# A change to a kernel

A Trainium2 kernel in raw Bass. Each change is traced through the code before it is run; then its result is given, and at the end why.

## The inputs

From the reference program:

~~~python
D_MODEL = 2048
BATCH = 1
SEQ = 256
DEPTH = 1
PLE_DIM = 256
EPS = 1e-6
GM_CHUNK = 128
GM_GROUP_DIM = 128
GM_GROUPS = D_MODEL // 256
GM_WIDTH = GM_GROUPS * GM_GROUP_DIM
DN_HEAD_DIM = 128
DN_HEADS = D_MODEL // DN_HEAD_DIM
DN_WIDTH = DN_HEADS * DN_HEAD_DIM
DN_CONV = 4
DN_CHUNK = 64
D_FF = ((-(-(8 * D_MODEL) // 3) + 255) // 256) * 256
IN_SIZES = (2 * GM_WIDTH, 3 * DN_WIDTH, DN_WIDTH, DN_HEADS, DN_HEADS, 2 * D_MODEL)
IN_WIDTH = sum(IN_SIZES)
IN_SPLIT_POINTS = tuple(int(c) for c in np.cumsum(IN_SIZES)[:-1])
kernel_name = "hybrid_gmlp_gated_deltanet_block"
~~~

The reference program's inputs, by name, type and shape:

~~~text
x: float32 [1, 256, 2048]
p: float32 [1, 1, 256, 256]
norm_mix: float32 [1, 2048]
w_in: float32 [1, 2048, 14368]
gm_v_norm: float32 [1, 1024]
gm_w_s: float32 [1, 8, 128, 128]
gm_b_s: float32 [1, 8, 128]
dn_conv_w: float32 [1, 4, 6144]
dn_a_log: float32 [1, 16]
dn_dt_bias: float32 [1, 16]
dn_out_norm: float32 [1, 128]
w_branch_a: float32 [1, 1024, 2048]
w_branch_b: float32 [1, 2048, 2048]
w_out: float32 [1, 2048, 2048]
norm_ffn: float32 [1, 2048]
w_gate_up: float32 [1, 2048, 11264]
w_down: float32 [1, 5632, 2048]
ple_norm: float32 [1, 2048]
w_ple_gate: float32 [1, 2048, 2048]
w_ple_proj: float32 [1, 256, 2048]
norm_final: float32 [2048]
~~~

## The kernel

This version passes the check below. Parts that the changes do not touch are left out, as marked.

~~~python
import itertools
import numpy as np
import concourse.bass as bass
from concourse import mybir
F32 = mybir.dt.float32
F32R = mybir.dt.float32r
ACT = mybir.ActivationFunctionType
ALU = mybir.AluOpType
ds = bass.ds
P = 128
SEQ = 256
D = 2048
TILES = SEQ // P
KD = D // P
HEADS = 16
GROUP = 4
NGROUPS = HEADS // GROUP
GM = 1024
GMT = GM // P
FF = 5632
KF = FF // P
PLE = 256
COLS = 256
WIDE = 512
HALF_K = 4
WIDE_K = 2
# ... lines 27 to 30 left out
BIG = 1e30
HID = D // P // HALF_K
HGM = GM // P // HALF_K
# ... lines 34 to 39 stand in the diff
BLK_U, BLK_V, BLK_Q, BLK_K, BLK_DV, BLK_Z, BLK_GA, BLK_GB = 0, 2, 4, 8, 12, 16, 20, 24
C_MIX, C_FFN, C_PLE, C_GMV, C_DNO, C_CONV = 0, 16, 32, 48, 56, 57
NCOL = C_CONV + 4 * 48
# ... lines 43 to 50 stand in the diff
    H0[_name], PER[_name], U0[_name] = _h, _per, (tuple(_u), _uses)
    _h += _n * _per
    _u = [_u[0] + _n * _uses[0], _u[1] + _n * _uses[1]]
# ... lines 54 to 56 left out
for _name, _n, _low in (("qkvz", 8 * NGROUPS, 7 * NGROUPS), ("u", 4, 4), ("ffn", 2 * FB, 2 * FB)):
    E0[_name], L0[_name] = _e, _l
    _e, _l = _e + _n, _l + _low
def half_of(phase, i, n):
    return H0[phase] + PER[phase] * i + n
# ... lines 62 to 68 stand in the diff
    cursor = [(nc.sbuf_base + 63) // 64 * 64]
    def at(name, shape, dt, offset=None):
        size = int(np.prod(shape[1:])) * 4
# ... lines 72 to 75 left out
    def sem(name):
        return nc.alloc_semaphore(name)
# ... lines 78 to 80 left out
    xT = at("xT", [P, KD, SEQ], F32)
    ax = at("ax", [P, KD, 2, SEQ], F32R)
    ahi, alo = ax[:, :, 0], ax[:, :, 1]
    region = cursor[0]
    cursor[0] += 2 * KF * SEQ * 4
    def shared(name, shape, dt, kib):
        return at(name, shape, dt, offset=region + int(kib * 1024))
# ... lines 88 to 103 left out
    diag = shared("diag", [P, 8, 32], F32, 73)
    vnew = shared("vnew", [P, 8, P], F32, 74)
    p32 = shared("p32", [P, 8, 32], F32, 78)
# ... lines 107 to 118 stand in the diff
    g1 = shared("g1", [48, SEQ], F32, 71)
    g2 = shared("g2", [48, SEQ], F32, 72)
    mask_m = shared("mask_m", [P, P], F32, 85)
    mask_q = shared("mask_q", [P, P], F32, 85.5)
    bg = shared("bg", [80, SEQ], F32, 86)
    ident = shared("ident", [P, P], F32, 87)
    ya = shared("ya", [P, GMT, 2, SEQ], F32R, 72)
    yahi, yalo = ya[:, :, 0], ya[:, :, 1]
    yb = shared("yb", [P, KD, 2, SEQ], F32R, 40)
    ybhi, yblo = yb[:, :, 0], yb[:, :, 1]
    mx = shared("mx", [P, KD, 2, SEQ], F32R, 0)
    mhi, mlo = mx[:, :, 0], mx[:, :, 1]
# ... lines 131 to 140 stand in the diff
    hv = at("hv", [48, 3], F32)
    tok = at("tok", [P, 5, TILES, HEADS], F32)
    length = at("length", [P, 3, 8], F32)
# ... lines 144 to 152 left out
    sqsum = at("sqsum", [P, 2, SEQ], F32)
# ... lines 154 to 157 left out
    mixed = squares
# ... lines 159 to 162 left out
    acc = [nc.alloc_psum_tensor(f"acc{n}", [P, 2, WIDE], F32) for n in range(2)]
    ps = [nc.alloc_psum_tensor(f"ps{n}", [P, 2, WIDE], F32) for n in range(2)]
    psf = [x[:].rearrange("p a n -> p (a n)") for x in ps]
    def heads(flat, width):
        return flat.rearrange("p (h n) -> p h n", n=width)
    accv = [a[:].rearrange("p m (q n) -> p m q n", q=2) for a in acc]
    spare = [x[:].rearrange("p m (q n) -> p m q n", q=2) for x in ps]
    psv = [heads(x, SEQ) for x in psf]
    psq = [heads(x, P) for x in psf]
    raw_in = [sem(f"raw_in{n}") for n in range(RING)]
    hi_done, lo_done, half_used = sem("hi_done"), sem("lo_done"), sem("half_used")
    acc_read = [sem(f"acc_read{n}") for n in range(2)]
    cols_in, x_in, ba_in, gm_in, gm_bias_in = (sem("cols_in"), [sem(f"x_in{n}") for n in range(5)], sem("ba_in"), sem("gm_in"),
                                                sem("gm_bias_in"))
    x_again = sem("x_again")
    pool_step, waits_carried = sem("pool_step"), sem("waits_carried")
    consts_made, wba_split = sem("consts_made"), sem("wba_split")
    sq_added, sq_summed, mean_inv, r_done = sem("sq_added"), sem("sq_summed"), sem("mean_inv"), sem("r_done")
# ... lines 181 to 184 left out
    low_taken, part_summed, pw_low = sem("low_taken"), sem("part_summed"), sem("pw_low")
    pre_done, conv_mac, conv_done, conv_silu = sem("pre_done"), sem("conv_mac"), sem("conv_done"), sem("conv_silu")
# ... lines 187 to 199 left out
    o_squared, o_scaled, diagT_in, eye_made, diag_turned = sem("o_squared"), sem("o_scaled"), sem("diagT_in"), sem("eye_made"), sem("diag_turned")
    gm_masked, v_gelu, v_mean, v_root, v_normed = sem("gm_masked"), sem("v_gelu"), sem("v_mean"), sem("v_root"), sem("v_normed")
    u_scaled, u_gelu, sv_out, sv_biased, ya_dve, ya_hi, ya_lo = (sem("u_scaled"), sem("u_gelu"), sem("sv_out"), sem("sv_biased"),
# ... lines 203 to 216 stand in the diff
    OUT_DVE, OUT_ACT, OUT_POOL, OUT_LAST = slice(0, 704), slice(704, 1536), slice(1536, 1792), slice(1792, D)
    def out_rows(m, part):
        return out_d[m * P:(m + 1) * P, part]
    def load_half(sp, src, row, h, n):
        if not (isinstance(h, int) and h < RING):
            sp.wait_ge(lo_done, h - RING + 1)
        sp.dma_start(raw[:, n % RING], src[ds(row, P), :].rearrange("p (k n) -> p k n", k=HALF_K)).then_inc(raw_in[n % RING], 16)
    def split_hi(act, phase, i, n):
# ... lines 225 to 227 left out
        act.wait_ge(raw_in[s], i * (16 * PER[phase] // RING) + 16 * (H0[phase] // RING + (n + LEAD) // RING + 1))
        if not (isinstance(h, int) and h < RING):
            act.wait_ge(half_used, h - RING + 1)
        nc.scalar.activation(whi[:, s], raw[:, s], ACT.Copy).then_inc(hi_done, 1)
    def split_lo(dve, phase, i, n):
# ... lines 233 to 236 left out
        nc.vector.tensor_tensor(wlo[:, s], raw[:, s], whi[:, s].bitcast(F32), ALU.subtract).then_inc(lo_done, 1)
# ... lines 238 to 245 left out
    def use_half(pe, phase, i, n, buf, first, last, h, x, rows=False, into=acc, low_first=False):
        s = n % RING
        if rows:
            pe.wait_ge(hi_done, half_of(phase, i, n) + 1)
# ... lines 250 to 254 left out
            pe.wait_ge(lo_done, half_of(phase, i, n) + 1)
# ... lines 256 to 259 left out
        else:
            def high(begin, end):
                pe.wait_ge(hi_done, half_of(phase, i, n) + 1)
# ... lines 263 to 307 left out
    def acc_free(pe, phase, i, buf, n):
        u = use_of(phase, i, buf, n)
        if not (isinstance(u, int) and u == 0):
            pe.wait_ge(acc_read[buf], u)
    def acc_full(eng, phase, i, end):
        eng.wait_ge(half_used, half_of(phase, i, end))
# ... lines 314 to 321 left out
    def carry_wait(eng):
        eng.sem_inc(waits_carried, 1)
    def bc(ap, n):
        return ap.unsqueeze(2).to_broadcast([ap.shape[0], ap.shape[1], n])
    def over(r, n):
        return r.unsqueeze(1).to_broadcast([r.shape[0], n, r.shape[1]])
    def piece(ap, j):
        return ap[:, 2 * j:2 * j + 2]
    def tiles(ap, blk):
        return ap[:, ds(2 * blk, 2)]
    X_PARTS = (slice(0, 2), slice(2, 4), slice(4, 8), slice(8, 12), slice(12, 16))
    with nc.Block() as block:
        @block.sync
        def _(sp):
            for c, part in enumerate(X_PARTS):
                sp.dma_start(xT[:, part], xT_d[:, part]).then_inc(x_in[c], 16)
                if c < RING:
                    load_half(sp, win, (BLK_V * HWIDE + c) * P, c, c)
            sp.dma_start(wba_sb[:], wba).then_inc(ba_in, 16)
            sp.dma_start(hv[32:48, 0:2], hv_d).then_inc(ba_in, 16)
# ... lines 342 to 346 left out
            with sp.Fori(0, NGROUPS) as g:
                w_in_block("qkvz", g, BLK_K + g, 0)
                w_in_block("qkvz", g, BLK_Q + g, HWIDE)
                w_in_block("qkvz", g, BLK_DV + g, 2 * HWIDE)
                w_in_block("qkvz", g, BLK_Z + g, 3 * HWIDE)
            w_in_block("u", 0, BLK_U, 0)
            w_in_block("u", 0, BLK_U + 1, HWIDE)
            with sp.Fori(0, MB) as i:
                for w, row, halves, n0 in ((win, BLK_GA * HWIDE, HWIDE, 0), (win, BLK_GB * HWIDE, HWIDE, HWIDE),
# ... lines 356 to 364 stand in the diff
                        for n in range(HID):
# ... lines 366 to 373 stand in the diff
                load_half(sp, wpg, n * P, half_of("ple", 0, n), n)
            for m in range(TILES):
                sp.wait_ge(out_dve, 2 * m + 1)
                sp.dma_start(out_rows(m, OUT_DVE), xtok[:, m, OUT_DVE]).then_inc(stored, 16)
                sp.wait_ge(out_dve, 2 * m + 2)
                sp.wait_ge(out_pool, m + 1)
                last = slice(OUT_POOL.start, OUT_LAST.stop)
                sp.dma_start(out_rows(m, last), xtok[:, m, last]).then_inc(stored, 16)
            sp.wait_ge(stored, 16 * 3 * TILES)
        @block.gpsimd
        def _(pool):
            g = nc.gpsimd
            def chain(ins, value):
                ins.then_inc(pool_step, 1)
                pool.wait_ge(pool_step, value)
            g.memset(ones[:], 1.0).then_inc(consts_made, 1)
            chain(g.memset(ident[:], 0.0), 1)
            g.affine_select(out=ident[:], in_=ident[:], compare_op=ALU.not_equal, fill=1.0, base=0,
                            pattern=[[-1, P]], channel_multiplier=1).then_inc(consts_made, 1)
            chain(g.memset(mask_m[:], 0.0), 2)
            g.affine_select(out=mask_m[:], in_=mask_m[:], compare_op=ALU.is_gt, fill=BIG, base=0,
                            pattern=[[-1, P]], channel_multiplier=1).then_inc(consts_made, 1)
            chain(g.memset(mask_q[:], 0.0), 3)
            g.affine_select(out=mask_q[:], in_=mask_q[:], compare_op=ALU.is_ge, fill=-BIG, base=0,
                            pattern=[[1, P]], channel_multiplier=-1).then_inc(consts_made, 1)
# ... lines 399 to 409 left out
            for q in range(8):
                pool.wait_ge(x0_sq, q + 1)
                g.tensor_tensor(sqsum[:], sqsum[:], piece(t[1], q % 2), ALU.add).then_inc(sq_added, 1)
# ... lines 413 to 434 left out
            def keep_k(n):
                pool.wait_ge(conv_silu, n)
                carry_wait(pool)
                g.tensor_copy(kend[:], conv[1][:, :, P:SEQ]).then_inc(k_kept, 1)
            keep_k(1)
            v0 = 4
# ... lines 441 to 445 left out
                pool.wait_ge(delta_out, 5 * d + 3)
                keep_k(2 * d + 3)
                square_o(d)
# ... lines 449 to 454 stand in the diff
            pool.dma_start(praw, pT_d).then_inc(p_in, 16)
            square_o(NGROUPS - 1)
            pool.wait_ge(delta_out, 5 * NGROUPS - 1)
            pool.dma_start(gmb[:].rearrange("p g n -> p (g n)"), gmb_d.to_broadcast([P, GM])).then_inc(gm_bias_in, 16)
            pool.wait_ge(gm_in, 16)
# ... lines 460 to 480 stand in the diff
                    pool.wait_ge(ff_silu, 2 * i + j + 1)
                    g.tensor_tensor(piece(t[1], j), piece(t[0], j), over(R[:], 2), ALU.mult).then_inc(ff_gate, 1)
# ... lines 483 to 491 stand in the diff
                    pool.wait_ge(ple_sq, 2 * u + m + 1)
                    x = xtok[:, m, c:c + w]
# ... lines 494 to 500 left out
        def _(pe):
            mm = nc.tensor.matmul
            def gemm(phase, i, n0, halves, buf, use, x, rows=False, after=None, h0=0):
                acc_free(pe, phase, i, buf, use)
                for n in range(halves):
                    use_half(pe, phase, i, n0 + n, buf, n == 0, n == halves - 1, h0 + n, x, rows)
                    if after and n in after:
                        after[n]()
            def gemm_pairs(phase, i, n0, halves, buf, use, x):
                acc_free(pe, phase, i, buf, use)
                for n in range(0, halves - 1, 2):
                    use_pair(pe, phase, i, n0 + n, buf, n == 0, n + 2 == halves, n, x, low_now())
                if halves % 2:
                    use_half(pe, phase, i, n0 + halves - 1, buf, False, True, halves - 1, x, low_first=low_now())
# ... lines 515 to 524 left out
            def r_columns():
                pe.wait_ge(r_done, 1)
# ... lines 527 to 676 left out
            def group(g, d):
                for p in range(8):
                    after = {n: (lambda fs: lambda: [f() for f in fs])(fs) for n, fs in stages(d, g, p * HID, HID).items()}
# ... lines 680 to 683 left out
            gemm("v", 0, 0, HWIDE, 0, 0, ax, rows=True,
                 after={0: x_part(1), 1: x_part(2), 3: x_part(3), 5: x_part(4)})
# ... lines 686 to 689 left out
            def spatial():
                pe.wait_ge(v_normed, TILES)
                pe.wait_ge(gm_masked, 1)
                pe.wait_ge(delta_act, 3 * NGROUPS)
                for x in (4, 5, 6, 7, 0, 1, 2, 3):
                    if x == 0:
                        pe.wait_ge(ps_free, NGROUPS + 1)
# ... lines 697 to 699 left out
            def last_steps(n0, width):
                return {n: (lambda fs: lambda: [f() for f in fs])(fs) for n, fs in stages(NGROUPS - 1, None, n0, width).items()}
            for p in range(4):
                gemm("u", 0, p * HID, HID, p % 2, p // 2, ax, after=last_steps(p * HID, HID))
            def operand_ready(done, last):
                return lambda: pe.wait_ge(done, last)
            def turn_mix(blk):
# ... lines 707 to 713 stand in the diff
                gemm("mix", i, HWIDE, HWIDE, 1, 0, ax, rows=True)
                if ready_a:
                    pe.wait_ge(ya_lo, 1)
                gemm("mix", i, 2 * HWIDE, HGMW, 0, 1, ya, rows=True, after=ready_a)
                if ready_b:
                    pe.wait_ge(yb_lo, 1)
# ... lines 720 to 757 stand in the diff
                    k = k0 + kt
                    xh, xl = ax[:, k, 0, m * P:(m + 1) * P], ax[:, k, 1, m * P:(m + 1) * P]
                    o = acc[buf][:, m, 0:COLS]
                    mm(o, xh, whi[:, s, kt], start=begin and kt == 0, stop=False, skip_group_check=True)
# ... lines 762 to 780 stand in the diff
                    acc_free(pe, "proj", 0, n, 0)
                    use_half(pe, "proj", 0, n, n, True, True, 0, px, rows=True)
# ... lines 783 to 792 stand in the diff
            acc_free(pe, "ple", 0, 1, 1)
            for n in range(HID):
                pe.wait_ge(lo_done, half_of("ple", 0, n0 + n) + 1)
# ... lines 796 to 800 left out
            for m in range(TILES):
                for n in range(HID):
                    pe.wait_ge(lo_done, half_of("ple", 0, n0 + n) + 1)
# ... lines 804 to 806 left out
        def _(act):
            f = nc.scalar.activation
            def split(phase, i, a, b):
                for n in range(a, b):
                    split_hi(act, phase, i, n)
            def root(n):
                act.wait_ge(mean_inv, 2 * n + 2)
                f(R[:], Rt[:], ACT.Sqrt).then_inc(r_done, 1)
            def low_part(phase, i, end, buf, dst):
                acc_full(act, phase, i, end)
                f(dst, accv[buf][:, :, 1], ACT.Copy).then_inc(low_taken, 1)
            def pre_part(p, g):
                if not (isinstance(g, int) and g == 0 and p < 2):
                    act.wait_ge(conv_done, 12 * g + 4 * (p // 2 - 1) + 2 * (p % 2 + 1))
                low_part("qkvz", g, (p + 1) * HID, p % 2, piece(pre, p % 2)[:, :, 4:])
            def z_part(g):
# ... lines 823 to 826 left out
                f(zt[:, 0], acc[0][:, 0], ACT.Copy).then_inc(low_taken, 1)
# ... lines 828 to 832 left out
            def silu_z(g):
                act.wait_ge(part_summed, 8 * g + 8)
                carry_wait(act)
                for m in range(TILES):
                    f(zt[:, m], zt[:, m], ACT.Silu, scale=rcol[:, m:m + 1]).then_inc(z_silu, 1)
            def norm_o(d):
                act.wait_ge(o_turned, d + 1)
                f(oT[:, ds(GROUP * d, GROUP)], psv[0], ACT.Copy, scale=cols[:, C_DNO:C_DNO + 1]).then_inc(ps_free, 1)
# ... lines 841 to 892 left out
            def copy_p32(d):
# ... lines 894 to 897 left out
                for a in range(2):
                    part = slice(32 * a, 32 * a + 32)
# ... lines 900 to 1028 left out
            def yb_high(d):
# ... lines 1030 to 1032 left out
                f(ybhi[:, 4 * d:4 * d + 4], oT[:, 4 * d:4 * d + 4], ACT.Copy).then_inc(yb_hi, 1)
            def u_part(b):
                act.wait_ge(q_meaned, NGROUPS)
                act.wait_ge(gram_q_out, NGROUPS)
                low_part("u", 0, (b + 1) * HID, b % 2, piece(t[0], b % 2))
            def ya_high(j):
                act.wait_ge(ya_dve, j + 1)
                f(yahi[:, 4 * j:4 * j + 4], ytmp[:, 4 * j:4 * j + 4], ACT.Copy).then_inc(ya_hi, 1)
            for n in range(PER["u"]):
# ... lines 1042 to 1052 left out
                if n == 9:
                    act.wait_ge(p_in, 16)
                    f(phi, praw, ACT.Copy).then_inc(p_hi, 1)
            def mix_high(blk):
                act.wait_ge(mix_turned, blk + 1)
                f(mhi[:, ds(4 * blk, 4)], psv[0], ACT.Copy).then_inc(mix_hi, 1)
            YS = {0: (lambda: yb_high(1),), 3: (lambda: norm_o(NGROUPS - 1),), 5: (lambda: yb_high(2),), 10: (lambda: ya_high(0),),
                  12: (lambda: ya_high(1),), 14: (lambda: yb_high(3),)}
            def mix(i, extra):
# ... lines 1062 to 1066 left out
                for j in range(2):
# ... lines 1068 to 1071 left out
                    for m in range(TILES):
                        f(sig[j][:, m], acc[j][:, m], ACT.Sigmoid, scale=rcol[:, m:m + 1]).then_inc(gate_sig, 1)
                    act.wait_ge(gate_sig, 4 * i + 2 * j + 2)
                    act.sem_inc(acc_read[j], 1)
                split_mix(2 * HWIDE, MIX)
            o_rt(NGROUPS - 1)
            u_part(3)
            u_block(3)
# ... lines 1080 to 1106 stand in the diff
                        root(1)
                    act.wait_ge(ff_scaled, 2 * i + b + 1)
                    f(piece(t[0], b), piece(t[0], b), ACT.Silu).then_inc(ff_silu, 1)
                    split("ffn", i, n + HID + (2 if first and b == 0 else 0), n + 2 * HID)
                    low_part("ffn", i, n + 2 * HID, 1, piece(t[2], b))
                    act.wait_ge(ff_prod, 2 * i + b + 1)
                    f(tiles(fhi, 2 * i + b), piece(t[2], b), ACT.Copy).then_inc(ff_hi, 1)
# ... lines 1114 to 1128 stand in the diff
                    act.wait_ge(ple_x, 2 * u - 3 + m)
                f(sig[u % 2][:, m, 0:w], acc[u % 2][:, m, 0:w], ACT.Sigmoid, scale=rcol[:, m:m + 1]).then_inc(ple_sig, 1)
            def ple_unit(u):
                acc_full(act, "ple", 0, min(HWIDE * (u + 1), 3 * HWIDE + HID))
                for m in range(TILES):
                    ple_sigmoid(u, m)
                act.wait_ge(ple_sig, 2 * u + 2)
                act.sem_inc(acc_read[u % 2], 1)
            def ple_square(u, m):
                c, w = UNITS[u]
                act.wait_ge(ple_x, 2 * u + m + 1)
                if u:
                    act.wait_ge(ple_sq, 2 * u + m - 1)
                f(squares[:, m, 0:w], xtok[:, m, c:c + w], ACT.Square, accum_out=xsum[:, m, u:u + 1]).then_inc(ple_sq, 1)
# ... lines 1143 to 1152 stand in the diff
                    for m in range(TILES):
                        ple_square((10, 18, 26, 30).index(n), m)
            for m in range(TILES):
# ... lines 1156 to 1163 left out
                f(xtok[:, m, OUT_ACT], xtok[:, m, OUT_ACT], ACT.Copy, scale=xroot[:, m:m + 1]).then_inc(out_act, 1)
# ... lines 1165 to 1167 left out
                act.dma_start(out_rows(m, OUT_ACT), xtok[:, m, OUT_ACT]).then_inc(stored, 16)
        @block.vector
        def _(dve):
            v = nc.vector
            def split(phase, i, a, b):
                for n in range(a, b):
                    split_lo(dve, phase, i, n)
            def mean(n):
                dve.wait_ge(sq_summed, n + 1)
                v.tensor_scalar(Rt[:], psf[0][:, 0:SEQ], 1.0 / D, EPS, ALU.mult, ALU.add).then_inc(mean_inv, 1)
                dve.wait_ge(mean_inv, 2 * n + 1)
                v.reciprocal(Rt[:], Rt[:]).then_inc(mean_inv, 1)
            def x_lo(c):
                dve.wait_ge(x_in[c], 16)
                for k in range(X_PARTS[c].start, X_PARTS[c].stop):
                    dve.wait_ge(x0_hi, k + 1)
                    ins = v.scalar_tensor_tensor(alo[:, k], xT[:, k], cols[:, C_MIX + k:C_MIX + k + 1], ahi[:, k].bitcast(F32),
# ... lines 1185 to 1190 left out
            def sum_parts(phase, n, buf, dst):
                dve.wait_ge(low_taken, L0[phase] + n + 1)
                v.tensor_tensor(dst, accv[buf][:, :, 0], dst, ALU.add).then_inc(part_summed, 1)
                dve.wait_ge(part_summed, E0[phase] + n + 1)
                dve.sem_inc(acc_read[buf], 1)
# ... lines 1196 to 1212 left out
            def convolve(c, p, g, pair):
# ... lines 1214 to 1216 left out
                for tap in range(4):
                    for n in range(2):
# ... lines 1219 to 1224 left out
                        else:
                            dve.wait_ge(conv_mac, 36 * g + 12 * p + 6 * pair + 2 * (tap - 1) + n + 1)
                            ins = v.scalar_tensor_tensor(y, src, w, y, ALU.mult, ALU.add)
# ... lines 1228 to 1428 left out
            def sv_bias():
                dve.wait_ge(sv_out, 1)
                dve.wait_ge(gm_bias_in, 16)
                for x in range(GMT):
                    ins = v.scalar_tensor_tensor(ytmp[:, x].rearrange("p (m t) -> p m t", m=TILES),
# ... lines 1434 to 1439 left out
            def ya_mult(j):
                if j == 0:
                    dve.wait_ge(sv_biased, 1)
                dve.wait_ge(u_gelu, 2 * j + 2)
                v.tensor_tensor(ytmp[:, 4 * j:4 * j + 4], ytmp[:, 4 * j:4 * j + 4], uT[:, 4 * j:4 * j + 4], ALU.mult).then_inc(ya_dve, 1)
            def ya_low(j):
                dve.wait_ge(ya_hi, j + 1)
                v.tensor_tensor(yalo[:, 4 * j:4 * j + 4], ytmp[:, 4 * j:4 * j + 4], yahi[:, 4 * j:4 * j + 4].bitcast(F32), ALU.subtract).then_inc(ya_lo, 1)
            for n in range(PER["u"]):
# ... lines 1449 to 1456 left out
                if n == 10:
                    dve.wait_ge(p_hi, 1)
                    v.tensor_tensor(plo, praw, phi.bitcast(F32), ALU.subtract).then_inc(p_lo, 1)
# ... lines 1460 to 1463 left out
            def take_lo(hi, lo, src, blk, done, signal):
                dve.wait_ge(done, blk + 1)
                v.tensor_tensor(tiles(lo, blk), src, tiles(hi, blk).bitcast(F32), ALU.subtract).then_inc(signal, 1)
            def mix_low(blk):
                dve.wait_ge(mix_hi, blk + 1)
                four = ds(4 * blk, 4)
                v.tensor_tensor(mlo[:, four], psv[0], mhi[:, four].bitcast(F32), ALU.subtract).then_inc(mix_lo, 1)
                dve.wait_ge(mix_lo, blk + 1)
                dve.sem_inc(ps_free, 1)
            def mix(i, extra):
# ... lines 1474 to 1478 left out
                for j, end in ((0, 2 * HWIDE + HGMW), (1, MIX)):
                    split_mix(0 if j == 0 else 2 * HWIDE + HGMW, end)
                    acc_full(dve, "mix", i, end)
                    dve.wait_ge(gate_sig, 4 * i + 2 * j + 2)
                    v.tensor_tensor(sig[j], acc[j][:], sig[j], ALU.mult).then_inc(mix_prod, 1)
                    dve.wait_ge(mix_prod, 3 * i + j + 1)
                    dve.sem_inc(acc_read[j], 1)
                v.tensor_tensor(mixed, sig[0], sig[1], ALU.add).then_inc(mix_prod, 1)
# ... lines 1487 to 1520 stand in the diff
                        mean(1)
                        dve.wait_ge(r_done, 2)
                    v.tensor_tensor(gate, gate, over(R[:], 2), ALU.mult).then_inc(ff_scaled, 1)
                    split("ffn", i, n + HID + (2 if first and b == 0 else 0), n + 2 * HID)
                    sum_parts("ffn", 2 * q + 1, 1, up)
                    dve.wait_ge(ff_gate, q + 1)
                    v.tensor_tensor(up, up, piece(t[1], b), ALU.mult).then_inc(ff_prod, 1)
                    take_lo(fhi, flo, up, q, ff_hi, ff_lo)
# ... lines 1529 to 1535 stand in the diff
                v.tensor_copy(pw[:, 1, WIDE * n:WIDE * (n + 1)], (ps if n > 1 else acc)[n % 2][:, 1]).then_inc(pw_done, 1)
                if n < 2:
                    dve.wait_ge(pw_done, n + 1)
                    dve.wait_ge(pw_low, n + 1)
                    dve.sem_inc(acc_read[n], 1)
            def ple_mean():
                dve.wait_ge(sq_summed, 3)
                v.tensor_scalar(xmean[:], psf[0][:, 0:TILES], 1.0 / D, EPS, ALU.mult, ALU.add).then_inc(mean_inv, 1)
                dve.wait_ge(mean_inv, 5)
                v.reciprocal(xmean[:], xmean[:]).then_inc(mean_inv, 1)
            def ple_add(u, m):
                c, w = UNITS[u]
                y, x = sig[u % 2][:, m, 0:w], xtok[:, m, c:c + w]
# ... lines 1549 to 1559 stand in the diff
                        ple_add((9, 17, 25, 29).index(n), m)
            dve.wait_ge(ple_sq, 2 * len(UNITS) - 2)
            for u in range(3):
                v.tensor_tensor(xpart[:], xpart[:] if u else xsum[:, :, 0], xsum[:, :, u + 1], ALU.add).then_inc(fin_part, 1)
                dve.wait_ge(fin_part, u + 1)
            v.tensor_scalar(xpart[:], xpart[:], 1.0 / D, EPS, ALU.mult, ALU.add).then_inc(fin_part, 1)
            dve.wait_ge(fin_part, 4)
            for m in range(TILES):
                ple_add(4, m)
                dve.wait_ge(ple_sq, 2 * len(UNITS) - 2 + m + 1)
                v.scalar_tensor_tensor(xmean[:, m:m + 1], xsum[:, m, 4:5], 1.0 / D, xpart[:, m:m + 1], ALU.mult, ALU.add).then_inc(fin_inv, 1)
# ... lines 1571 to 1574 left out
                v.tensor_scalar(xtok[:, m, OUT_DVE], xtok[:, m, OUT_DVE], xroot[:, m:m + 1], None, ALU.mult).then_inc(out_dve, 1)
                v.scalar_tensor_tensor(xtok[:, m, OUT_LAST], xtok[:, m, OUT_LAST], xroot[:, m:m + 1], gfin[:, OUT_LAST], ALU.mult,
                                       ALU.mult).then_inc(out_dve, 1)
def halves(w):
    k, n = w.shape
    x = w.reshape(k // (HALF_K * P), HALF_K, P, n // COLS, COLS).transpose(3, 0, 2, 1, 4)
    return np.ascontiguousarray(x.reshape(-1, HALF_K * COLS))
def wide_halves(w):
    k, n = w.shape
    x = w.reshape(k // (WIDE_K * P), WIDE_K, P, n // WIDE, WIDE).transpose(3, 0, 2, 1, 4)
    return np.ascontiguousarray(x.reshape(-1, HALF_K * COLS))
def features(a, n):
    return np.ascontiguousarray(a.reshape(SEQ, n, P).transpose(2, 1, 0))
def kernel(**inputs):
# ... lines 1589 to 1593 left out
    wba = np.zeros((D, 48), np.float32)
    wba[:, 0:16] = w_in[:, ba0:ba0 + HEADS]
    wba[:, 32:48] = w_in[:, ba0 + HEADS:ba0 + 2 * HEADS]
    def per_feature(x):
        return x.reshape(-1, P).T
    conv_w = a["dn_conv_w"][0]
    arrays = {
# ... lines 1601 to 1610 stand in the diff
            + [per_feature(conv_w[t]) for t in range(4)], axis=1)),
        "hv": np.ascontiguousarray(np.stack([a["dn_dt_bias"][0], a["dn_a_log"][0]], axis=1)),
        "gmw": np.ascontiguousarray(a["gm_w_s"][0].transpose(2, 0, 1)),
        "gmb": np.ascontiguousarray(a["gm_b_s"][0].reshape(1, GM)),
        "fin": np.ascontiguousarray(a["norm_final"].reshape(1, D)),
# ... lines 1616 to 1622 left out
~~~

## The check

Each version is built for the chip and then run in the instruction-level simulator with its race detector on. The run must end, and the outputs must be finite and agree with the reference within bounds. A version can fail by a data race, a semaphore race, a deadlock, NaN or inf, wrong values, a read of memory that it has not written, or a refusal by the build. The simulator fills memory that was never written with NaN and refuses most reads of bytes that still belong to an earlier tile.

## Change 1, to the kernel above

~~~diff
--- before.py
+++ after.py
@@ -34,6 +34,7 @@
 HFF = KF // HALF_K
 HWIDE = D // P // WIDE_K
 HGMW = GM // P // WIDE_K
+HFFW = KF // WIDE_K
 GH = 8 * HID
 NB = D // COLS
 FB = FF // COLS
@@ -43,8 +44,8 @@
 MIX = 3 * HWIDE + HGMW
 MB = D // WIDE
 PLAN = [("v", 1, 2 * HWIDE, (1, 1)), ("qkvz", NGROUPS, GH, (4, 4)), ("u", 1, 4 * HID, (2, 2)),
-        ("mix", MB, MIX, (2, 2)), ("out", 2, 4 * HID, (2, 2)), ("ffn", FB // 2, 4 * HID, (2, 2)),
-        ("down", 2, 4 * HFF, (2, 2)), ("proj", 1, 4, (1, 1)), ("ple", 1, 3 * HWIDE + 2 * HID, (3, 2))]
+        ("mix", MB, MIX, (2, 2)), ("out", 1, MB * HWIDE, (2, 2)), ("ffn", FB // 2, 4 * HID, (2, 2)),
+        ("down", 1, MB * HFFW, (2, 2)), ("proj", 1, 4, (1, 1)), ("ple", 1, 3 * HWIDE + 2 * HID, (3, 2))]
 H0, PER, U0 = {}, {}, {}
 _h, _u = 0, [0, 0]
 for _name, _n, _per, _uses in PLAN:
@@ -62,7 +63,7 @@
 def use_of(phase, i, buf, n):
     base, per = U0[phase]
     return base[buf] + per[buf] * i + n
-def build(nc, win, wba, wa, wb, wo, wgu, wd, wpg, wpp, xT_d, pT_d, cols_d, hv_d, gmw_d, gmb_d, fin_d, out_d):
+def build(nc, win, wba, wa, wb, wo, wgu, wd, wpg, wpp, xT_d, xk_d, pT_d, cols_d, hv_d, gmw_d, gmb_d, fin_d, out_d):
     scratch_m = nc.dram_tensor("inv_in", (8, 4, 32, 32), F32, kind="Internal").ap()
     scratch_g = nc.dram_tensor("gate_rows", (HEADS, SEQ), F32, kind="Internal").ap()
     scratch_x = nc.dram_tensor("inv_out", (8, 4, 8, 4, 32), F32, kind="Internal").ap()
@@ -107,12 +108,12 @@
     p64 = shared("p64", [64, 8, 64], F32, 79)
     state = shared("state", [P, GROUP, P], F32, 83)
     vg = xT[:].rearrange("p k n -> p (k n)")[:, 0:TILES * GM].rearrange("p (m n) -> p m n", m=TILES)
+    xtok = xT[:].rearrange("p k n -> p (k n)").rearrange("p (m n) -> p m n", m=TILES)
     zt = xT[:].rearrange("p k n -> p (k n)")[:, TILES * GM:TILES * (GM + WIDE)].rearrange("p (m n) -> p m n", m=TILES)
     uT = shared("uT", [P, GMT, SEQ], F32, 28)
     gb = shared("gb", [P, GROUP, SEQ], F32, 28)
     gmw = shared("gmw", [P, GMT, P], F32, 24)
     gmb = shared("gmb", [P, GMT, P], F32, 36)
-    eye_m = shared("eye_m", [P, P], F32, 36)
     ytmp = shared("ytmp", [P, GMT, SEQ], F32, 16)
     wba_sb = shared("wba_sb", [P, KD, 48], F32, 62)
     wsp = shared("wsp", [P, KD, 112], F32R, 74)
@@ -131,10 +132,9 @@
     fx = shared("fx", [P, KF, 2, SEQ], F32R, 0)
     fhi, flo = fx[:, :, 0], fx[:, :, 1]
     pw = shared("pw", [P, TILES, D], F32, 0)
-    xtok = shared("xtok", [P, TILES, D], F32, 16)
     gfin = shared("gfin", [P, D], F32, 32)
-    eye = shared("eye", [P, P], F32, 40)
     cols = at("cols", [P, NCOL], F32)
+    eye = cols[:, C_CONV:C_CONV + P]
     ones = at("ones", [P, P], F32)
     R = at("R", [P, SEQ], F32)
     Rt = at("Rt", [P, SEQ], F32)
@@ -203,14 +203,13 @@
                                                                sem("ya_dve"), sem("ya_hi"), sem("ya_lo"))
     z_silu, yb_hi, yb_lo = sem("z_silu"), sem("yb_hi"), sem("yb_lo")
     gate_sig, mix_prod, mix_turned, mix_hi, mix_lo = sem("gate_sig"), sem("mix_prod"), sem("mix_turned"), sem("mix_hi"), sem("mix_lo")
-    eye_mix = sem("eye_mix")
-    res = [{k: sem(f"{k}{n}") for k in ("xh", "x", "sq", "gain", "added", "hi", "lo")} for n in range(2)]
+    res = [{k: sem(f"{k}{n}") for k in ("x", "turned", "sq", "added", "hi", "lo")} for n in range(2)]
     ff_scaled, ff_silu, ff_gate, ff_prod, ff_hi, ff_lo = (sem("ff_scaled"), sem("ff_silu"), sem("ff_gate"), sem("ff_prod"),
                                                         sem("ff_hi"), sem("ff_lo"))
     p_in, p_hi, p_lo, pw_done = sem("p_in"), sem("p_hi"), sem("p_lo"), sem("pw_done")
     ple_tile, ple_sig, ple_prod, ple_x, ple_sq, ple_gain = (sem("ple_tile"), sem("ple_sig"), sem("ple_prod"), sem("ple_x"),
                                                           sem("ple_sq"), sem("ple_gain"))
-    eye_again, fin_in, x_turned, x_copied = sem("eye_again"), sem("fin_in"), sem("x_turned"), sem("x_copied")
+    eye_again, fin_in = sem("eye_again"), sem("fin_in")
     fin_part, fin_inv, fin_root = sem("fin_part"), sem("fin_inv"), sem("fin_root")
     out_dve, out_act, out_pool, stored = sem("out_dve"), sem("out_act"), sem("out_pool"), sem("stored")
     UNITS = ((0, WIDE), (WIDE, WIDE), (2 * WIDE, WIDE), (3 * WIDE, COLS), (3 * WIDE + COLS, COLS))
@@ -356,9 +355,9 @@
                                            (wa, 0, HGMW, 2 * HWIDE), (wb, 0, HWIDE, 2 * HWIDE + HGMW)):
                     for n in range(halves):
                         load_half(sp, w, (row + i * halves + n) * P, half_of("mix", i, n0 + n), n0 + n)
-            with sp.Fori(0, 2) as i:
-                for n in range(4 * HID):
-                    load_half(sp, wo, (i * (4 * HID) + n) * P, half_of("out", i, n), n)
+            with sp.Fori(0, MB) as b:
+                for n in range(HWIDE):
+                    load_half(sp, wo, (b * HWIDE + n) * P, H0["out"] + b * HWIDE + n, n)
             with sp.Fori(0, FB // 2) as i:
                 for b in range(2):
                     for up in range(2):
@@ -366,8 +365,8 @@
                             m = (2 * b + up) * HID + n
                             load_half(sp, wgu, ((2 * i + b + up * FB) * HID + n) * P, half_of("ffn", i, m), m)
             with sp.Fori(0, 2) as i:
-                for n in range(4 * HFF):
-                    load_half(sp, wd, (i * (4 * HFF) + n) * P, half_of("down", i, n), n)
+                for n in range(2 * HFFW):
+                    load_half(sp, wd, (i * (2 * HFFW) + n) * P, H0["down"] + i * (2 * HFFW) + n, n)
             for n in range(PER["proj"]):
                 load_half(sp, wpp, n * P, half_of("proj", 0, n), n)
             for n in range(PER["ple"]):
@@ -449,6 +448,10 @@
             v0 += (NGROUPS - 1) * INV_STEPS
             invert(NGROUPS - 1, v0)
             v0 += INV_STEPS
+            pool.wait_ge(conv_done, 12 * NGROUPS)
+            chain(g.memset(eye, 0.0), v0 + 1)
+            g.affine_select(out=eye, in_=eye, compare_op=ALU.not_equal, fill=1.0, base=0,
+                            pattern=[[-1, P]], channel_multiplier=1).then_inc(eye_again, 1)
             pool.wait_ge(vT_out, NGROUPS)
             pool.dma_start(gmw[:], gmw_d).then_inc(gm_in, 16)
             pool.wait_ge(k_scaled, NGROUPS)
@@ -460,21 +463,17 @@
             g.affine_select(out=gmw[:], in_=gmw[:], compare_op=ALU.is_ge, fill=0.0, base=0,
                             pattern=[[0, GMT], [1, P]], channel_multiplier=-1).then_inc(gm_masked, 1)
             pool.wait_ge(sv_out, 1)
-            pool.dma_start(xT[:], xT_d).then_inc(x_again, 16)
-            pool.wait_ge(sv_biased, 1)
-            chain(g.memset(eye_m[:], 0.0), v0 + 1)
-            g.affine_select(out=eye_m[:], in_=eye_m[:], compare_op=ALU.not_equal, fill=1.0, base=0,
-                            pattern=[[-1, P]], channel_multiplier=1).then_inc(eye_mix, 1)
+            pool.dma_start(xtok, xk_d).then_inc(x_again, 16)
             def residual(n):
                 s = res[n]
                 pool.wait_ge(sq_summed, n + 1)
                 g.memset(sqsum[:], 0.0).then_inc(s["added"], 1)
                 pool.wait_ge(s["added"], 1)
-                with pool.Fori(0, 2) as i:
-                    for q in range(4):
-                        pool.wait_ge(s["sq"], 4 * i + q + 1)
-                        g.tensor_tensor(sqsum[:], sqsum[:], piece(t[1], q % 2), ALU.add).then_inc(s["added"], 1)
-                        pool.wait_ge(s["added"], 4 * i + q + 2)
+                for q in range(MB):
+                    pool.wait_ge(s["sq"], q + 1)
+                    for a in range(2):
+                        g.tensor_tensor(sqsum[:], sqsum[:], piece(t[1], a), ALU.add).then_inc(s["added"], 1)
+                        pool.wait_ge(s["added"], 2 * q + a + 2)
             residual(0)
             with pool.Fori(0, FB // 2) as i:
                 for j in range(2):
@@ -483,9 +482,6 @@
             residual(1)
             pool.wait_ge(half_used, H0["proj"])
             pool.dma_start(gfin[:], fin_d.to_broadcast([P, D])).then_inc(fin_in, 16)
-            chain(g.memset(eye[:], 0.0), v0 + 2)
-            g.affine_select(out=eye[:], in_=eye[:], compare_op=ALU.not_equal, fill=1.0, base=0,
-                            pattern=[[-1, P]], channel_multiplier=1).then_inc(eye_again, 1)
             pool.wait_ge(fin_in, 16)
             for u, (c, w) in enumerate(UNITS[:-1]):
                 for m in range(TILES):
@@ -707,7 +703,7 @@
                 pe.wait_ge(mix_prod, 3 * blk + 3)
                 pe.wait_ge(ps_free, NGROUPS + 1 + blk)
                 for x in range(8):
-                    last = nc.tensor.transpose(psq[0][:, x], mixed[:, x % 2, x // 2 * P:(x // 2 + 1) * P], eye_m[:])
+                    last = nc.tensor.transpose(psq[0][:, x], mixed[:, x % 2, x // 2 * P:(x // 2 + 1) * P], eye)
                 last.then_inc(mix_turned, 1)
             def mix(i, gate={}, ready_a={}, ready_b={}):
                 gemm("mix", i, 0, HWIDE, 0, 0, ax, rows=True, after=gate)
@@ -720,38 +716,29 @@
                 gemm("mix", i, 2 * HWIDE + HGMW, HWIDE, 1, 1, yb, rows=True, after=ready_b)
             mix(0, {2: lambda: turn_o(NGROUPS - 1), 4: spatial}, {1: operand_ready(ya_lo, 2)},
                 {2 * d - 1: operand_ready(yb_lo, d + 1) for d in range(1, NGROUPS)})
-            pe.wait_ge(eye_mix, 1)
+            pe.wait_ge(eye_again, 1)
             with pe.Fori(1, MB) as i:
                 mix(i, {1: lambda: turn_mix(i - 1)})
+            def turn_x(n, q):
+                pe.wait_ge(res[n]["x"], q + 1)
+                if q >= 2:
+                    pe.wait_ge(res[n]["sq"], q - 1)
+                for x in range(8):
+                    last = nc.tensor.transpose(psq[q % 2][:, x], xtok[:, x % 2, (4 * q + x // 2) * P:(4 * q + x // 2 + 1) * P], eye)
+                last.then_inc(res[n]["turned"], 1)
             pe.wait_ge(mix_lo, MB - 1)
-            first = {1: lambda: turn_mix(MB - 1), 2: operand_ready(mix_lo, MB)}
-            for b in range(4):
-                gemm("out", 0, b * HID, HID, b % 2, b // 2, mx, after=first if b == 0 else None)
-            with pe.Fori(1, 2) as i:
-                for b in range(4):
-                    gemm_pairs("out", i, b * HID, HID, b % 2, b // 2, mx)
+            for b in range(MB):
+                after = {1: lambda: turn_x(0, b - 1)} if b else {1: lambda: turn_mix(MB - 1), 2 * MB - 3: operand_ready(mix_lo, MB)}
+                gemm("out", 0, b * HWIDE, HWIDE, b % 2, b // 2, mx, rows=True, after=after)
             def ffn_sum():
                 pe.wait_ge(res[0]["added"], 9)
                 sum_squares(1)
             def ple_sum():
                 pe.wait_ge(res[1]["added"], 9)
-                pe.wait_ge(pw_low, 4)
-                pe.wait_ge(pw_done, 4)
                 for m in range(TILES):
                     for k in range(2):
                         last = mm(psf[0][:, m:m + 1], sqsum[:, k, m * P:(m + 1) * P], ones[:, 0:1], start=(k == 0), stop=(k == 1))
                 last.then_inc(sq_summed, 1)
-            def turn_x(part):
-                pe.wait_ge(res[1]["x"], 4 * part + 4)
-                if part == 0:
-                    pe.wait_ge(mean_inv, 5)
-                    pe.wait_ge(eye_again, 1)
-                else:
-                    pe.wait_ge(x_copied, 2)
-                for m in range(TILES):
-                    for k in range(8):
-                        last = nc.tensor.transpose(psq[m][:, k], xT[:, 8 * part + k, m * P:(m + 1) * P], eye[:])
-                last.then_inc(x_turned, 1)
             def narrow(n, k0, buf, m, begin, end):
                 s = n % RING
                 for kt in range(HALF_K):
@@ -762,19 +749,18 @@
                     mm(o, xh, wlo[:, s, kt], start=False, stop=False, skip_group_check=True)
                     last = mm(o, xl, whi[:, s, kt], start=False, stop=end and kt == HALF_K - 1, skip_group_check=True)
                 return last
-            pe.wait_ge(res[0]["lo"], 6)
-            first = {0: {2: operand_ready(res[0]["lo"], 8)}, 1: {0: ffn_sum}}
+            pe.wait_ge(res[0]["lo"], 12)
+            first = {0: {0: lambda: turn_x(0, 3), 2: operand_ready(res[0]["lo"], KD)}, 1: {0: ffn_sum}}
             for b in range(4):
                 gemm("ffn", 0, b * HID, HID, b % 2, b // 2, ax, after=first.get(b))
             with pe.Fori(1, FB // 2) as i:
                 for b in range(4):
                     gemm_pairs("ffn", i, b * HID, HID, b % 2, b // 2, ax)
             pe.wait_ge(ff_lo, FB - 2)
-            for b in range(4):
-                gemm("down", 0, b * HFF, HFF, b % 2, b // 2, fx, after={HFF - 2: operand_ready(ff_lo, FB)} if b == 0 else None)
-            with pe.Fori(1, 2) as i:
-                for b in range(4):
-                    gemm_pairs("down", i, b * HFF, HFF, b % 2, b // 2, fx)
+            pe.wait_ge(mean_inv, 3)
+            for b in range(MB):
+                after = {1: lambda: turn_x(1, b - 1)} if b else {FB - 3: operand_ready(ff_lo, FB)}
+                gemm("down", 0, b * HFFW, HFFW, b % 2, b // 2, fx, rows=True, after=after)
             pe.wait_ge(p_lo, 1)
             for n in range(PER["proj"]):
                 if n < 2:
@@ -783,10 +769,11 @@
                 else:
                     use_half(pe, "proj", 0, n, n - 2, True, True, 0, px, rows=True, into=ps)
             def turn_last():
-                pe.wait_ge(res[1]["lo"], 8)
-                turn_x(1)
-            pe.wait_ge(res[1]["lo"], 6)
-            first = {0: ple_sum, 2: lambda: turn_x(0), 5: turn_last}
+                pe.wait_ge(pw_low, 4)
+                pe.wait_ge(pw_done, 4)
+                turn_x(1, 3)
+            pe.wait_ge(res[1]["lo"], 12)
+            first = {1: turn_last, 5: lambda: (ple_sum(), pe.wait_ge(res[1]["lo"], KD))}
             for u in range(3):
                 gemm("ple", 0, u * HWIDE, HWIDE, u % 2, u // 2, ax, rows=True, after=first if u == 0 else None)
             n0 = 3 * HWIDE
@@ -1080,27 +1067,33 @@
             mix(0, YS)
             with act.Fori(1, MB) as i:
                 mix(i, {3: (lambda: mix_high(i - 1),)})
-            def residual(n, phase, halves, extra={}):
+            def x_high(n, q, gain):
                 s = res[n]
-                def blocks(i, extra):
-                    for b in range(4):
-                        for h in range(b * halves, (b + 1) * halves):
-                            split(phase, i, h, h + 1)
-                            for stage in extra.get(h, ()):
-                                stage()
-                        act.wait_ge(s["gain"], 4 * i + b + 1)
-                        f(tiles(ahi, 4 * i + b), piece(t[0], b % 2), ACT.Copy).then_inc(s["hi"], 1)
-                        act.wait_ge(s["added"], 1 + 4 * i + (0, 0, 1, 2)[b])
-                        f(piece(t[1], b % 2), tiles(xT, 4 * i + b), ACT.Square).then_inc(s["sq"], 1)
-                if extra:
-                    blocks(0, extra)
-                with act.Fori(1 if extra else 0, 2) as i:
-                    blocks(i, {})
-            residual(0, "out", HID, {2: (lambda: mix_high(MB - 1),)})
+                act.wait_ge(s["turned"], q + 1)
+                for k in range(4 * q, 4 * q + 4):
+                    f(ahi[:, k], psv[q % 2][:, k % 4], ACT.Copy, scale=cols[:, gain + k:gain + k + 1]).then_inc(s["hi"], 1)
+                if q:
+                    act.wait_ge(s["added"], 2 * q + 1)
+                act.wait_ge(s["lo"], 4 * q + 4)
+                f(t[1][:], psv[q % 2], ACT.Square).then_inc(s["sq"], 1)
+            def residual(n, phase, halves, gain, extra={}):
+                for b in range(MB):
+                    for h in range(halves):
+                        split(phase, 0, b * halves + h, b * halves + h + 1)
+                        if b and h == 2:
+                            x_high(n, b - 1, gain)
+                        for stage in extra.get(b * halves + h, ()):
+                            stage()
+            residual(0, "out", HWIDE, C_FFN, {2: (lambda: mix_high(MB - 1),)})
             def ffn(i, first=False):
                 for b in range(2):
                     n = 2 * b * HID
-                    split("ffn", i, n, n + HID)
+                    if first and b == 0:
+                        split("ffn", i, 0, 1)
+                        x_high(0, MB - 1, C_FFN)
+                        split("ffn", i, 1, HID)
+                    else:
+                        split("ffn", i, n, n + HID)
                     low_part("ffn", i, n + HID, 0, piece(t[0], b))
                     if first and b == 0:
                         split("ffn", i, HID, HID + 2)
@@ -1114,15 +1107,11 @@
             ffn(0, first=True)
             with act.Fori(1, FB // 2) as i:
                 ffn(i)
-            residual(1, "down", HFF)
+            residual(1, "down", HFFW, C_PLE)
             for n in range(PER["proj"]):
                 split("proj", 0, n, n + 1)
                 acc_full(act, "proj", 0, n + 1)
                 f(pw[:, 0, WIDE * n:WIDE * (n + 1)], (ps if n > 1 else acc)[n % 2][:, 0], ACT.Copy).then_inc(pw_low, 1)
-            def copy_x(part):
-                act.wait_ge(x_turned, part + 1)
-                for m in range(TILES):
-                    f(xtok[:, m, 8 * P * part:8 * P * (part + 1)], psf[m], ACT.Copy).then_inc(x_copied, 1)
             def ple_sigmoid(u, m):
                 w = UNITS[u][1]
                 if u >= 2:
@@ -1143,10 +1132,10 @@
             for n in range(PER["ple"]):
                 split_hi(act, "ple", 0, n)
                 if n == 2:
+                    x_high(1, MB - 1, C_PLE)
+                if n == 7:
                     act.wait_ge(mean_inv, 6)
                     f(rcol[:], xmean[:], ACT.Sqrt).then_inc(r_done, 1)
-                if n in (4, 7):
-                    copy_x(n // 7)
                 if n in (8, 16, 24, 28):
                     ple_unit((8, 16, 24, 28).index(n))
                 if n in (10, 18, 26, 30):
@@ -1487,34 +1476,37 @@
             mix(0, YS)
             with dve.Fori(1, MB) as i:
                 mix(i, {3: (lambda: mix_low(i - 1),)})
+            def x_low(n, q, gain):
+                s = res[n]
+                for k in range(4 * q, 4 * q + 4):
+                    dve.wait_ge(s["hi"], 4 * q + 2 * (k % 4 // 2) + 2)
+                    v.scalar_tensor_tensor(alo[:, k], psv[q % 2][:, k % 4], cols[:, gain + k:gain + k + 1], ahi[:, k].bitcast(F32),
+                                           ALU.mult, ALU.subtract).then_inc(s["lo"], 1)
             def residual(n, phase, halves, gain, extra={}):
                 s = res[n]
-                def blocks(i, extra):
-                    for b in range(4):
-                        for h in range(b * halves, (b + 1) * halves):
-                            split(phase, i, h, h + 1)
-                            for stage in extra.get(h, ()):
-                                stage()
-                        acc_full(dve, phase, i, (b + 1) * halves)
-                        q = 4 * i + b
-                        x, part = tiles(xT, q), accv[b % 2]
-                        v.tensor_tensor(x, part[:, :, 0], x, ALU.add).then_inc(s["xh"], 1)
-                        dve.wait_ge(s["xh"], q + 1)
-                        v.tensor_tensor(x, part[:, :, 1], x, ALU.add).then_inc(s["x"], 1)
-                        dve.wait_ge(s["x"], q + 1)
-                        dve.sem_inc(acc_read[b % 2], 1)
-                        v.tensor_tensor(piece(t[0], b % 2), x, bc(cols[:, ds(gain + 2 * q, 2)], SEQ), ALU.mult).then_inc(s["gain"], 1)
-                        take_lo(ahi, alo, piece(t[0], b % 2), q, s["hi"], s["lo"])
-                if extra:
-                    blocks(0, extra)
-                with dve.Fori(1 if extra else 0, 2) as i:
-                    blocks(i, {})
+                for b in range(MB):
+                    for h in range(halves):
+                        split(phase, 0, b * halves + h, b * halves + h + 1)
+                        if b and h == 2:
+                            x_low(n, b - 1, gain)
+                        for stage in extra.get(b * halves + h, ()):
+                            stage()
+                    acc_full(dve, phase, 0, (b + 1) * halves)
+                    x = xtok[:, :, WIDE * b:WIDE * (b + 1)]
+                    v.tensor_tensor(x, acc[b % 2][:], x, ALU.add).then_inc(s["x"], 1)
+                    dve.wait_ge(s["x"], b + 1)
+                    dve.sem_inc(acc_read[b % 2], 1)
             dve.wait_ge(x_again, 16)
-            residual(0, "out", HID, C_FFN, {2: (lambda: mix_low(MB - 1),)})
+            residual(0, "out", HWIDE, C_FFN, {2: (lambda: mix_low(MB - 1),)})
             def ffn(i, first=False):
                 for b in range(2):
                     n, q, gate, up = 2 * b * HID, 2 * i + b, piece(t[0], b), piece(t[2], b)
-                    split("ffn", i, n, n + HID)
+                    if first and b == 0:
+                        split("ffn", i, 0, 1)
+                        x_low(0, MB - 1, C_FFN)
+                        split("ffn", i, 1, HID)
+                    else:
+                        split("ffn", i, n, n + HID)
                     sum_parts("ffn", 2 * q, 0, gate)
                     if first and b == 0:
                         split("ffn", i, HID, HID + 2)
@@ -1529,7 +1521,7 @@
             ffn(0, first=True)
             with dve.Fori(1, FB // 2) as i:
                 ffn(i)
-            residual(1, "down", HFF, C_PLE)
+            residual(1, "down", HFFW, C_PLE)
             for n in range(PER["proj"]):
                 split("proj", 0, n, n + 1)
                 acc_full(dve, "proj", 0, n + 1)
@@ -1549,11 +1541,12 @@
                 dve.wait_ge(ple_sig, 2 * u + m + 1)
                 v.tensor_tensor(y, y, pw[:, m, c:c + w], ALU.mult).then_inc(ple_prod, 1)
                 dve.wait_ge(ple_prod, 2 * u + m + 1)
-                dve.wait_ge(x_copied, 4)
                 v.tensor_tensor(x, x, y, ALU.add).then_inc(ple_x, 1)
             for n in range(PER["ple"]):
                 split_lo(dve, "ple", 0, n)
-                if n == 1:
+                if n == 2:
+                    x_low(1, MB - 1, C_PLE)
+                if n == 6:
                     ple_mean()
                 if n in (9, 17, 25, 29):
                     for m in range(TILES):
@@ -1601,10 +1594,10 @@
         "win": np.concatenate([halves(w_in[:, :GM]), wide_halves(w_in[:, GM:2 * GM]), halves(w_in[:, 2 * GM:ba0 - D]), wide_halves(w_in[:, ba0 - D:ba0]),
                                wide_halves(w_in[:, ba0 + 2 * HEADS:])], axis=0),
         "wba": np.ascontiguousarray(wba.reshape(KD, P, 48).transpose(1, 0, 2)),
-        "wa": wide_halves(a["w_branch_a"][0]), "wb": wide_halves(a["w_branch_b"][0]), "wo": halves(a["w_out"][0]),
-        "wgu": halves(a["w_gate_up"][0]), "wd": halves(a["w_down"][0]), "wpg": np.concatenate([wide_halves(a["w_ple_gate"][0][:, :3 * WIDE]), halves(a["w_ple_gate"][0][:, 3 * WIDE:])], axis=0),
+        "wa": wide_halves(a["w_branch_a"][0]), "wb": wide_halves(a["w_branch_b"][0]), "wo": wide_halves(a["w_out"][0]),
+        "wgu": halves(a["w_gate_up"][0]), "wd": wide_halves(a["w_down"][0]), "wpg": np.concatenate([wide_halves(a["w_ple_gate"][0][:, :3 * WIDE]), halves(a["w_ple_gate"][0][:, 3 * WIDE:])], axis=0),
         "wpp": wide_halves(a["w_ple_proj"][0]),
-        "xT": features(a["x"][0], KD), "pT": features(a["p"][0, 0], PLE // P),
+        "xT": features(a["x"][0], KD), "xk": np.ascontiguousarray(a["x"][0].reshape(TILES, P, D).transpose(1, 0, 2)), "pT": features(a["p"][0, 0], PLE // P),
         "cols": np.ascontiguousarray(np.concatenate([
             per_feature(a["norm_mix"][0]), per_feature(a["norm_ffn"][0]), per_feature(a["ple_norm"][0]),
             per_feature(a["gm_v_norm"][0]), per_feature(a["dn_out_norm"][0])]
~~~

### Trace

1. Hunks in order.
- Constants and PLAN: `HFFW = 22`; "out" becomes 1 x 32 halves and "down" 1 x 88.
- `build` gains `xk_d`.
- `xtok` becomes a view of `xT`; `eye_m` goes; `eye` becomes `cols[:, 57:185]`.
- `res` semaphores become x, turned, sq, added, hi, lo; `eye_mix`, `x_turned` and `x_copied` go.
- SP: wo and wd loads use new loops.
- Pool: `eye` is made after the last `invert`; `x_again` loads `xk_d`; the sum loop is unrolled; the later `eye` build goes.
- PE: `turn_x(n, q)` into ps0/ps1; row-form out and down; new waits around ffn, proj and ple.
- ACT: `x_high`, new `residual`, no `copy_x`.
- DVE: `x_low`, new `residual`, and no `x_copied` wait.
- Host: `wide_halves` for wo and wd, plus array `xk`.

2. Half counts. HID = 16//4 = 4, HWIDE = 8, HFF = 11. Old out: 2*16 = 32; new: 4*8 = 32. Old down: 2*44 = 88; new: 4*22 = 88. Every later H0 is unchanged. RING must divide MIX = 28, since the mix loop indexes slots by n, and its value is not printed. SP strides of 8 and 44 keep `n % RING` aligned with the half number for RING 2 or 4. Wo has 4*8*128 = 4096 rows; the last load starts at row (3*8+7)*128 = 3968 and ends at 4096.

3. Accumulator uses. Out had 2 instances of (2,2) and now has one. PE takes acc[b%2] with use b//2: two per buffer. DVE adds one `acc_read[b % 2]` per b, after waiting `s["x"] >= b+1`. Counts and U0 fall together.

4. Data layout. `xT` holds 16*256 = 4096 floats per partition; `xtok` is 2*2048 = 4096. `xk` is (2,128,2048) transposed to (128,2,2048): the same layout. The row gemm gives acc[:, m, 0:512] with tokens on partitions, matching `xtok[:, :, WIDE * b:WIDE * (b + 1)]`. The reload still covers all of xT and still follows `pool.wait_ge(sv_out, 1)`; DVE still waits `x_again`. How the dict reaches `build` is left out; both orders read xT, xk, pT.

5. Is `eye` written over live conv weights? NCOL = 57+192 = 249, so 57..184 is in bounds and misses every gain column. `pre_part` shows 12 conv_done per group; the pool waits for 12*NGROUPS = 48. Could that wait hang? The next pool wait on another engine is `vT_out >= NGROUPS`; by its name it concerns the transposed v of the last group, but the producer is left out. The printed `pre_part` waits show conv_done advancing through each group. The chain value v0+1 is the value the old `eye_m` chain used, and no printed chain stands between. PE waits `eye_again` before the first `turn_mix`.

6. Out, b=0. PE waits mix_lo 3, which covers k 0..11, or wide halves 0..5. After half 1 comes `turn_mix(3)`; after half 2*4-3 = 5 it waits mix_lo 4, before half 6 reads k 12,13. ACT and DVE run mix_high/mix_low(3) after split 2, which needs no later PE half with RING 4. The count resolves.

7. Out, b=1..3. After half 1, `turn_x(0, b-1)` waits x >= b, supplied at the end of DVE's previous block. ACT and DVE make the split calls of h = 0, 1, 2 and then wait for turned and hi. PE needs only halves 0 and 1 split to reach the transposes, so there is no cycle. ps0 at q=0 was last read by mix_low(3), whose mix_lo 4 PE awaited. ps1 at q=1 comes after the x_again chain behind sv_out.

8. Do ACT and DVE meet in one PSUM bank? psv[q%2] is four 1 KiB columns: 0,1 in bank one, 2,3 in bank two. DVE waits hi >= 4q+2 for the first two and 4q+4 for the last two, so ACT has left each bank. Square waits `s["lo"] >= 4q+4`. By the Trainium skill on PSUM, even two reads of a bank x quadrant collide; these waits separate them. Each `scalar_tensor_tensor` has one PSUM tensor input, as it must.

9. Reuse of ps. q=2 waits sq >= 1 and q=3 waits sq >= 2; sq q follows both ACT copies and DVE reads. Transpose slot x takes token tile x%2, feature x//2, so columns 128x form psv column x//2 with 256 tokens in order. Correct.

10. Pool sum. memset gives added 1; q=0 waits 2,3; q=1 gives 4,5; q=3 gives 8,9. ACT before Square q waits 2q+1: 3, 5, 7. For q=0 the old wait for added 1 is gone. Is t[1] busy? The memset touches sqsum only. For n=1, the pool's t[1] writes and DVE's reads precede ff_prod, which ACT awaited. For n=0, ACT has waited `mix_turned` 4 in `mix_high(MB - 1)`, after PE's last reads of `mixed`, which lies in t[1]; x_again, gm_masked and sv_out precede x. `ffn_sum` and `ple_sum` want 9: reached.

11. ffn entry. PE waits lo 12, covering narrow halves 0..2; after half 0 it issues turn_x(0,3); after half 2 it waits lo 16. ACT and DVE make only the split call of n = 0 before x_high/x_low(0,3). It progresses. ffn_sum writes ps0 after added 9, hence after sq 3.

12. Down. ff_lo 20 covers halves 0..19; after half 19 it waits 22. `mean_inv >= 3` means mean(1) has finished reading ps0. ax is rewritten only after turned, when PE has left ffn.

13. Projection halves 2,3 write ps0 and ps1, which held turn_x(1,2) and turn_x(1,1). PE has waited only sq >= 1. Is this a race? PE must wait hi_done and lo_done of those proj halves. The ACT split follows Square(1,2) in the stream and its increment is attached to the instruction; the DVE reads precede that Square through `s["lo"]`. The Trainium skill on PSUM says ScalarE and VectorE queues are strict FIFO and attached updates fire on completion. Ordered.

14. ple. After half 1 PE waits pw_low 4 and pw_done 4, so ps1 is free, then turn_x(1,3). ACT and DVE answer at n==2. After half 5 come ple_sum into ps0 and lo 16, before half 6 reads k 12. Leaving LEAD out of the count, DVE's ple_mean at n==6 and ACT's root at n==7 need at most half_used 7-4+1 = 4 relative to the phase; PE has used 6. mean_inv runs 4 to 5 and 6.

15. Removed `x_copied` wait. `ple_add` reads pw: the ACT and DVE copies reach pw_low/pw_done 4, then turned, hi, and DVE's own wait in x_low(1,3). It modifies xtok after the same chain, so PE's transposes have read it. gfin at 32 KiB is still behind `half_used >= H0["proj"]`.

16. Weighing. No fault was found. The riskiest new access is the projection's write of ps0 after turn_x(1,2), closed by `act.wait_ge(s["lo"], 4 * q + 4)` before Square plus the later hi_done increment. Second is eye over the conv weights, closed by `pool.wait_ge(conv_done, 12 * NGROUPS)`. The forecast is a pass.

Verdict before the run: it passes the check (chance of passing: 80 in 100).

### Result

The version failed with a data race.

~~~text
RaceCondition: Single-core race (core 0)
READ(rcol_104) without proper synchronization with prior op WRITE(rcol_104) which is Activation instruction #962, but this READ is only synchronized with Activation instructions through #960.
Prior Instruction I-10257 : ACT Activation wait:S[mean_inv]>=6 out=[dt.float32@rcol_104_set:[[2, 128], [1, 2]]] in=[dt.float32@xmean_107_set:[[2, 128], [1, 2]], 0, 1, 0] func=ActivationFunctionType.Sqrt  update:S[r_done]++1
Current Instruction I-10262 : ACT Activation wait:S[half_used]>=580 out=[dt.float32@t0_113_set:[[1024, 128], [1, 512]]] in=[dt.float32@acc0_set:[[1024, 128], [1, 512]], 0, dt.float32@rcol_104_set:[[2, 128], [1, 1]], 0] func=ActivationFunctionType.Sigmoid  update:S[ple_sig]++1
~~~

## Why change 1 failed

Another version passed the same check. Against the failing version:

~~~diff
--- before.py
+++ after.py
@@ -1118,6 +1118,8 @@
                     act.wait_ge(ple_x, 2 * u - 3 + m)
                 f(sig[u % 2][:, m, 0:w], acc[u % 2][:, m, 0:w], ACT.Sigmoid, scale=rcol[:, m:m + 1]).then_inc(ple_sig, 1)
             def ple_unit(u):
+                if u == 0:
+                    act.wait_ge(r_done, 3)
                 acc_full(act, "ple", 0, min(HWIDE * (u + 1), 3 * HWIDE + HID))
                 for m in range(TILES):
                     ple_sigmoid(u, m)
~~~

ACT writes `rcol` and then reads it with no wait that covers the write. The change moves `f(rcol[:], xmean[:], ACT.Sqrt).then_inc(r_done, 1)` from `n == 2` to `n == 7`. At `n == 8`, `ple_unit(0)` reads `rcol[:, m:m + 1]` as the Sigmoid's scale. Its wait is `half_used` >= 572 + 8 = 580, as the message prints. PE reaches 580 by using half 7, whose `hi_done` comes from a split issued before the Sqrt. The message states the checker's rule: the read must be synchronized with instruction #962, but it is covered only through #960.

Before the change, the Sqrt at `n == 2` stood before the split of half 7, so the same `half_used` wait covered it. `copy_x` gave a second path. Its first copies, issued after the Sqrt, raised `x_copied` to 2. PE's `turn_x(1)` waited for that, and ACT's second `copy_x` waited `x_turned` 2.

The repair `act.wait_ge(r_done, 3)` waits for the Sqrt's own increment, the third after `root(0)` and `root(1)`. It orders the pair, so it is a cure.

On the chip (not run) harm is unclear. The VectorE skill page measured stale same-engine scalar operands, including a ScalarE accumulator output used as the next op's `scale`. It also says, for DVE, that one intervening op removes this; here the `split_hi` at `n == 8` intervenes on ACT.

The trace in hindsight. Step 14 went wrong. It says "ACT's root at n==7 need at most half_used 7-4+1 = 4", a count that leaves out LEAD (with LEAD the need is 7), and checks only that the moved Sqrt can start. It never asks who reads `rcol` next or what makes the write complete first. The printed `if n in (8, 16, 24, 28)` puts `ple_unit(0)` one turn later, and the Sigmoid line names `rcol[:, m:m + 1]`. The same PE arithmetic, 572 + 8 against the `hi_done` of half 7, shows the wait reaches only work issued before the Sqrt.

Step 15 lists the removed `x_copied` wait for `pw` and `xtok`, but leaves out that the deleted `copy_x` round trip through PE also ordered `rcol`. That omission alone is not the fault: with the Sqrt still at `n == 2`, the `hi_done` of half 7 would have covered it. Step 16 then ranks two other accesses as riskiest and states that no fault was found.

Step 5 closes the `conv_done` wait partly on what the name of `vT_out` suggests, which proves nothing; the passing version shows that wait does not hang.

To carry over. When a small same-engine write is moved later, or a round trip through another engine is deleted between it and its reader, find the wait that covers that write's own increment. A wait on another engine covers, of the waiting engine's own work, only what that engine's waits had covered, directly or through other engines.
